# A change to a kernel

A Trainium2 kernel in raw Bass. Each change is traced through the code before it is run; then its result is given, and at the end why.

## The inputs

From the reference program:

~~~python
D_MODEL = 1024
BATCH = 1
SEQ = 256
DEPTH = 2
HEAD_DIM = 64
NA_HEADS = 8
DIFF_HEADS = 4
GQA_Q_HEADS = 8
GQA_KV_HEADS = 2
BRANCH_WIDTH = 512
N_BRANCHES = 3
D_FF = 2816
GRID_W = 64
NA_WIN_ROWS = 8
NA_WIN_COLS = 16
WINDOW = 128
BLOCK = 128
T5_BUCKETS = 32
T5_MAX_DIST = 128
T5_HEADS = DIFF_HEADS + GQA_Q_HEADS
NEG_INF = -1e30
EPS = 1e-6
PROJ_SPLITS = (
    NA_HEADS * HEAD_DIM, NA_HEADS * HEAD_DIM, NA_HEADS * HEAD_DIM,
    DIFF_HEADS * 2 * HEAD_DIM, DIFF_HEADS * 2 * HEAD_DIM, DIFF_HEADS * 2 * HEAD_DIM,
    GQA_Q_HEADS * HEAD_DIM, GQA_KV_HEADS * HEAD_DIM, GQA_KV_HEADS * HEAD_DIM,
)
W_IN_COLS = sum(PROJ_SPLITS)
PROJ_OFFSETS = tuple(sum(PROJ_SPLITS[:i + 1]) for i in range(len(PROJ_SPLITS) - 1))
CHUNK = 64
N_MEM = 256
N_A_LAYERS = DEPTH // 2
N_B_LAYERS = DEPTH - N_A_LAYERS
MAIN_WIDTH = 3 * D_MODEL // 4
MEM_WIDTH = D_MODEL // 4
MIX_WIDTH = MAIN_WIDTH + MEM_WIDTH
HG_HEAD_DIM = 128
HG_HEADS = MAIN_WIDTH // HG_HEAD_DIM
MEM_HEADS = 4
def setup_inputs(seed=0):
    out = dict(first_inputs(seed))
    for name, value in second_inputs(seed + 1).items():
        if name != "x":
            out[name + "_2"] = value
    return out
def setup_inputs(seed=0):
    import zlib
    import numpy as np
    out = dict(_drawn_inputs(seed))
    spreads = {}
    factors = {'b_gate': 8.0,
     'na_rpb': 3.627,
     'diff_subln_g': 3.693,
     'gqa_sink': 8.0,
     'ffn1_norm_2': 4.724,
     'mix_norm_2': 3.891,
     'mem_norm_2': 8.0,
     'mem_q_gain_2': 8.0,
     'mem_k_gain_2': 8.0,
     'hgrn_o_gain_2': 5.566,
     'fox_q_gain_2': 25.037,
     'kv_norm_2': 8.0,
     'fox_f_bias_2': 5.952,
     'fox_k_gain_2': 21.96,
     'ffn2_norm_2': 5.561}
    for name, (base, spread) in spreads.items():
        noise = np.random.default_rng([zlib.crc32(name.encode()), seed]).standard_normal(out[name].shape)
        drawn = base * np.exp(spread * noise) if base else spread * noise
        out[name] = __import__('jax').numpy.asarray(drawn.astype(out[name].dtype))
    for name, factor in factors.items():
        out[name] = (out[name] * factor).astype(out[name].dtype)
    return out
~~~

## The kernel

This version passes the check below. Parts that the changes do not touch are left out, as marked.

~~~python
import math
from contextlib import ExitStack
import numpy as np
import concourse.bass as bass
from concourse import mybir
F32 = mybir.dt.float32
F32R = mybir.dt.float32r
ALU = mybir.AluOpType
ACT = mybir.ActivationFunctionType
AX_X = mybir.AxisListType.X
P = 128
D_MODEL = 1024
SEQ = 256
DEPTH = 2
D_FF = 2816
KT = D_MODEL // P
FT = D_FF // P
TT = SEQ // P
HD = 64
EPS = 1e-6
SCALE = HD ** -0.5
NEG = -1e30
GRID_W = 64
RING = 4
# ... lines 25 to 27 left out
C_ID, C_BLK, C_PRE, C_ONE, C_NAM, C_SEG, C_LEFT, C_HM, C_CAUS, C_HOT, C_GM, C_END = np.cumsum(
    [0, P, P, P, P, GRID_W, 7 * P, P, 8 * P, TT * SEQ, 512, 512]).tolist()
R_NORM, R_FINAL, R_FFN1, R_MIX, R_MEM, R_KV, R_FFN2 = 0, 48, 56, 72, 88, 104, 112
R_BG, R_LB, R_HG, R_SUB, R_MQ, R_MK, R_FQ, R_FK, R_FB = 0, 48, 54, 55, 57, 59, 61, 62, 63
# ... lines 32 to 74 left out
        self.fill = [0] * 8
        self.o = 0
        self.link = 0
    def use(self, bank):
        self.fill[bank] += 1
        return self.fill[bank]
# ... lines 81 to 89 left out
def mixed_transformer(nc, A, C, out):
    def k_tiles(w):
        return w.rearrange("(k p) n -> p k n", p=P)
    ffn_w = [(A["ffn_w_gate"][l, j], A["ffn_w_up"][l, j], A["ffn_w_down"][l, j])
# ... lines 94 to 111 stand in the diff
                 + [("gqa", 8 + j, 8 * P + (j // 2) * HD) for j in range(4)])
    MIX_STEPS = [7, 8, 10, 11, 13, 15, 16, 18, 19, 21, 22, 24, 25, 26]
# ... lines 114 to 117 left out
    t5_tab = nc.dram_tensor("t5_tab", [12, 512], F32).ap()
    rpb_tab = nc.dram_tensor("rpb_tab", [DEPTH, 120, P], F32).ap()
    with ExitStack() as ctx:
        def sb(name, shape, dt=F32):
            return ctx.enter_context(nc.sbuf_tensor(name, shape, dt))
        def sem(name):
            return ctx.enter_context(nc.semaphore(name))
# ... lines 125 to 129 left out
        xT = sb("xT", [P, KT, SEQ])
        sq = sb("sq", [P, KT, SEQ])
        h = sb("h", [P, KT, 2 * SEQ], F32R)
        rstd = sb("rstd", [P, SEQ])
        accT = sb("accT", [P, 2, 2, SEQ])
        cst = sb("cst", [P, C_SEG])
        rows = sb("rows", [P, 2, P])
        cols = sb("cols", [P, 2, P])
# ... lines 138 to 160 left out
        K = 1024
# ... lines 162 to 169 left out
        kdup = at("kdup", 24 * K, [P, 2, SEQ])
# ... lines 171 to 174 left out
        biasr = at("biasr", 71 * K, [P, 4, 3 * P])
# ... lines 176 to 186 left out
        hcst = at("hcst", 48 * K, [P, 16 * P])
# ... lines 188 to 199 left out
        fz = at("fz", 80 * K, [P, 4, SEQ])
        fln = at("fln", 84 * K, [P, TT, P])
        fdn = at("fdn", 85 * K, [P, TT, 12])
        caus = at("caus", 85 * K + 256, [P, TT, SEQ])
        ps = ctx.enter_context(nc.psum_tensor("ps", [P, 8, 512], F32))
        ident, blk, pre, one = (cst[:, c:c + P] for c in (C_ID, C_BLK, C_PRE, C_ONE))
        gain = lambda tile, row: cols[:, tile, row:row + 1]
        hcs = lambda c: c - C_SEG
        raw_in = [sem(f"raw_in{i}") for i in range(RING)]
        hi_done, lo_done = sem("hi_done"), sem("lo_done")
# ... lines 210 to 221 stand in the diff
        y_hi, y_lo = sem("y_hi"), sem("y_lo")
        gate_done = sem("gate_done")
        qn_sq, qn_rs, qn_done = sem("qn_sq"), sem("qn_rs"), sem("qn_done")
        f_gate, lf_done = sem("f_gate"), sem("lf_done")
        hx_ready, hs_ready, ho_sq, ho_rs, ho_n, hx_copied = (sem(x) for x in (
            "hx_ready", "hs_ready", "ho_sq", "ho_rs", "ho_n", "hx_copied"))
        bias_in = [sem(f"bias_in{i}") for i in range(4)]
        bias_masked = sem("bias_masked")
        nat_in = [sem("nat_in0"), sem("nat_in1")]
        cst_in, hot_in, vec_in, hcst_in, tab_out = sem("cst_in"), sem("hot_in"), sem("vec_in"), sem("hcst_in"), sem("tab_out")
        zeroed, small_in, small_exp, small_done, nat_turned, t5_done = (sem(x) for x in (
# ... lines 233 to 239 stand in the diff
                (0, R_FINAL, 0, A["final_g"].rearrange("(k p) -> k p", p=P)),
                (0, R_FFN1, 0, A["ffn1_norm_2"].rearrange("l (k p) -> (l k) p", p=P)),
                (0, R_MIX, 0, A["mix_norm_2"].rearrange("l (k p) -> (l k) p", p=P)),
# ... lines 243 to 314 left out
        def _(pool):
# ... lines 316 to 326 left out
            pool.dma_start(sinkc[:, :, :], bass.AP(A["gqa_sink"].tensor, 0, [[0, P], [8, DEPTH], [1, 8]])).then_inc(vec_in, 16)
            for l in range(DEPTH):
                pool.dma_start(rpbp[0:120, l, 48:79], A["na_rpb"][l].rearrange("h r c -> (h r) c")).then_inc(small_in, 16)
            pool.wait_ge(small_in, 16 * DEPTH)
            pool.dma_start(rpb_tab.rearrange("l r c -> r l c"), rpbp[0:120, :, :]).then_inc(tab_out, 16)
# ... lines 332 to 376 stand in the diff
            mm = nc.tensor.matmul
            def fill(b):
# ... lines 379 to 384 stand in the diff
                if not isinstance(e, int) or e >= 2:
                    pe.wait_ge(acc_free, e - 1)
            def product(dst, r, col, rhs, first, last):
                mm(dst, whi[:, r, col:col + P], rhs, start=first, stop=False, skip_group_check=True)
                return mm(dst[:, 0:SEQ], wlo[:, r, col:col + P], rhs[:, 0:SEQ], start=False, stop=last,
                          skip_group_check=True)
# ... lines 391 to 400 stand in the diff
                    elif mid:
                        mid()
            def h_in(k):
                if k % 2 == 0:
                    pe.wait_ge(h_lo, 4 * (n.h - 1) + k // 2 + 1)
# ... lines 406 to 466 left out
            for kind, *arg in PLAN:
                if kind == "load":
# ... lines 469 to 472 left out
                    for j in range(4):
                        for k in (2 * j, 2 * j + 1):
                            for t in range(TT):
                                last = nc.tensor.transpose(ps[:, 4 + j, (k % 2) * SEQ + t * P:(k % 2) * SEQ + (t + 1) * P],
                                                           natl[:, arg[0], t, k * P:(k + 1) * P], ident)
# ... lines 478 to 497 stand in the diff
                    n.g += 2
# ... lines 499 to 531 stand in the diff
                            for kk in range(4):
                                k = 4 * (s % 6) + kk if s < 5 else 4 * (s - 6) + kk
# ... lines 534 to 541 stand in the diff
                    n.x += 4
                elif kind == "mix":
# ... lines 544 to 741 left out
        def _(act_e):
            n = Place()
            fn = nc.scalar.activation
            guard = [None, None]
            def split(g, gr):
                if isinstance(g, int) and g >= TOTAL:
                    return
                act_e.wait_ge(raw_in[gr % RING], 4 * g + (16 - 4 * (gr % RING)))
# ... lines 750 to 767 stand in the diff
                    fn(d, src, ACT.Ln, bias=epsc[:, 0:1], scale=1.0 / width).then_inc(drained[b], 1)
                for b in drains:
                    act_e.wait_ge(drained[b], n.fill[b])
                fn(dst, dst, ACT.Exp, scale=-0.5).then_inc(done, 1)
# ... lines 772 to 829 left out
            for kind, *arg in PLAN:
# ... lines 831 to 848 stand in the diff
                elif kind == "mem":
# ... lines 850 to 858 left out
                elif kind == "ffn":
# ... lines 860 to 885 left out
                    n.e += FT
                    n.c += FT
# ... lines 888 to 907 stand in the diff
                    l = arg[0]
                    mid, end = unit_steps(MIX_UNITS, Lmix, PTmix, ymix, lambda k: k)
                    for s in range(27):
# ... lines 911 to 914 left out
                            rows_out(vnat[:, :, v * P:v * P + m], ps[:, 6, 0:TT * m].rearrange("p (t n) -> p t n", t=TT))
# ... lines 916 to 927 stand in the diff
                            end(MIX_STEPS.index(s))
# ... lines 929 to 933 left out
                elif kind == "branch":
                    Lw = Lmix[:, 0].rearrange("p c a n -> p (c a n)")
                    for s in range(6):
# ... lines 937 to 943 left out
                        if s == 2:
                            act_e.wait_ge(ho_n, n.o)
                            fn(ymix[:, 4:8, 0:SEQ], sq[:, 4:8, :], ACT.Copy).then_inc(y_hi, 1)
                        if s >= 4:
                            act_e.wait_ge(hf_ready, 4 * n.h + 2 * (s - 4) + 2)
                            j = 4 * (s - 4)
                            fn(h[:, j:j + 4, 0:SEQ], gates[:, 8 + j:12 + j, :], ACT.Copy).then_inc(h_hi, 2)
                    n.g += 6
                    n.e += 6
                    n.h += 1
                elif kind == "out":
                    for s in range(4):
# ... lines 956 to 961 stand in the diff
                    n.x += 4
                elif kind == "hgrn":
# ... lines 964 to 1094 left out
        def _(dve):
            n = Place()
            v = nc.vector
            def link(ins):
                n.link += 1
                ins.then_inc(dve_link, 1)
                dve.wait_ge(dve_link, n.link)
            def split(g, gr):
                if isinstance(g, int) and g >= TOTAL:
                    return
                dve.wait_ge(hi_done, g + 1)
                v.tensor_tensor(wlo[:, gr % RING, :], raw[:, gr % RING, :], whi[:, gr % RING, :].bitcast(F32), ALU.subtract)\
# ... lines 1107 to 1115 stand in the diff
                dve.wait_ge(qn_rs, n.q)
                v.scalar_tensor_tensor(dst, dst, g_col, qn[:, :, :], ALU.mult, ALU.mult).then_inc(qn_done, 1)
# ... lines 1118 to 1120 left out
            def unit_steps(units, L, y, ytile, layer=0):
# ... lines 1122 to 1170 left out
                def end(k):
# ... lines 1172 to 1191 left out
                    if 0 <= k - 2 < len(units) and units[k - 2][0] != "diff":
                        n.y_hi += 1
                        dve.wait_ge(y_hi, n.y_hi)
                        yt = y[:, ytile(k - 2), :]
                        if units[k - 2][0] == "fox":
                            v.tensor_tensor(yt[:, SEQ:], sq[:, k - 2, :], yt[:, 0:SEQ].bitcast(F32), ALU.subtract).then_inc(y_lo, 1)
                        else:
# ... lines 1199 to 1205 stand in the diff
            link(v.tensor_copy(cols[:, :, :].rearrange("p a n -> p (a n)"), ps[:, 4, 0:SEQ]))
            dve.wait_ge(filled[5], 1)
            v.tensor_tensor(t5s[0:12, :], ps[0:12, 5, :], hot[0:12, 512:1024], ALU.add).then_inc(t5_done, 1)
            lam4 = lamp[:, :, :, :].rearrange("p l (a b) n -> p l a b n", b=2)
            for l in range(DEPTH):
                link(v.tensor_tensor(lam4[:, l, :, 0, :], lam4[:, l, :, 0, :], lam4[:, l, :, 1, :], ALU.mult))
                link(v.tensor_reduce(lamw[:, l, 0:2], lam4[:, l, :, 0, :], AX_X, ALU.add))
# ... lines 1213 to 1218 stand in the diff
            link(v.reciprocal(lbc[:, 2, :], lbc[:, 1, :]))
            link(v.tensor_tensor(lbc[:, 1, :], lbc[:, 1, :], lbc[:, 2, :], ALU.mult))
# ... lines 1221 to 1231 left out
            for kind, *arg in PLAN:
                if kind == "load":
                    for j in range(4):
                        dve.wait_ge(nat_turned, n.x + j + 1)
                        if n.x:
                            dve.wait_ge(h_lo, 4 * n.h)
                        v.tensor_copy(xT[:, 2 * j:2 * j + 2, :].rearrange("p a n -> p (a n)"), ps[:, 4 + j, :]).then_inc(x_ready, 1)
                    n.x += 4
                elif kind == "stats":
# ... lines 1241 to 1260 stand in the diff
                    for k in range(KT):
                        ins = v.scalar_tensor_tensor(xT[:, k, :], xT[:, k, :], gain(0, R_FINAL + k), rstd[:, :], ALU.mult, ALU.mult)
                        if k % 2:
                            ins.then_inc(x_ready, 1)
                    n.x += 4
                elif kind == "mem":
# ... lines 1267 to 1272 left out
                    n.e += 2
# ... lines 1274 to 1285 stand in the diff
                        dve.wait_ge(act_hi, q0 + i + 1)
                        a_t = act[:, bass.ds(2 * i, 2), :]
                        v.tensor_tensor(a_t[:, :, SEQ:], b1, a_t[:, :, 0:SEQ].bitcast(F32), ALU.subtract).then_inc(act_lo, 1)
# ... lines 1289 to 1316 stand in the diff
                    l = arg[0]
                    mid, end = unit_steps(MIX_UNITS, Lmix, ymix, lambda k: k, l)
                    for s in range(27):
# ... lines 1320 to 1334 left out
                        elif s == 14:
                            dve.wait_ge(acc_copied, c + 1)
                            dve.wait_ge(filled[6], n.fill[6])
                            b = 2 * (e % 2)
                            for g_ in range(2):
                                src = slice(HD * g_, HD * g_ + HD)
# ... lines 1341 to 1347 stand in the diff
                            n.post += 1
                            dve.wait_ge(z_post, n.post)
# ... lines 1350 to 1358 left out
                elif kind == "branch":
                    Lw = Lmix[:, 0].rearrange("p c a n -> p (c a n)")
                    d4 = sq[:, 4:8, :].rearrange("p a n -> p (a n)")
                    for s in range(6):
# ... lines 1363 to 1379 left out
                        v.tensor_tensor(gt, ps[:, b:b + 2, :].rearrange("p b (a n) -> p (b a) n", a=2), gt, ALU.mult)\
                            .then_inc(acc_free, 1)
                        if s >= 2:
                            dve.wait_ge(acc_free, n.e + s + 1)
                            g0_ = gates[:, j:j + 4, :]
                            if i == 2:
                                link(v.tensor_tensor(g0_, g0_, gt, ALU.add))
                            else:
                                v.tensor_tensor(gt, g0_, gt, ALU.add).then_inc(hf_ready, 2)
                                dve.wait_ge(h_hi, 4 * n.h + 2 * (s - 4) + 2)
                                v.tensor_tensor(h[:, j:j + 4, SEQ:], gt, h[:, j:j + 4, 0:SEQ].bitcast(F32), ALU.subtract)\
                                    .then_inc(h_lo, 2)
                    n.g += 6
                    n.e += 6
                    n.h += 1
                elif kind == "out":
                    for s in range(4):
# ... lines 1397 to 1406 stand in the diff
                    n.x += 4
                elif kind == "hgrn":
# ... lines 1409 to 1504 left out
                elif kind == "kv":
                    for s in range(7):
# ... lines 1507 to 1510 left out
                        if s < 3:
                            add_up(fk[:, 2 * s:2 * s + 2, :], c, e, e)
                        elif s < 6:
# ... lines 1514 to 1521 stand in the diff
                    n.c += 7
                elif kind == "kvpost":
                    for j in range(3):
                        qk_norm(fk[:, 2 * j:2 * j + 2, :], gain(1, R_FK))
                    v.tensor_scalar(fz[:, 0, :], fz[:, 0, :], gain(1, R_FB), None, ALU.add).then_inc(fz_ready, 1)
# ... lines 1527 to 1608 left out
~~~

## The check

Each version is built for the chip and then run in the instruction-level simulator with its race detector on. The run must end, and the outputs must be finite and agree with the reference within bounds. A version can fail by a data race, a semaphore race, a deadlock, NaN or inf, wrong values, a read of memory that it has not written, or a refusal by the build. The simulator fills memory that was never written with NaN and refuses most reads of bytes that still belong to an earlier tile. The race detector takes semaphore waits and drains, with what follows from them, as order. Queue order serves between TensorE's matmuls and transposes, except in the row-tile case below; on another engine it does not order a compute instruction's write after an earlier compute instruction's read, whatever the distance. It also counts as data races, when nothing orders them, two engines on one PSUM bank and 32-partition quadrant, reads included; two matmuls from different row tiles of one tiling mode into one bank and quadrant; and two Pool instructions in which different Q7 cores both read or both write the same 16 partitions, the cores being counted from each operand's start partition. A wait on an engine's compute instruction covers its earlier compute instructions. Most reads of SBUF or PSUM bytes last written under another tensor's name are refused, padding included.

## Change 1, to the kernel above

~~~diff
--- before.py
+++ after.py
@@ -94,18 +94,19 @@
              for l in range(DEPTH) for j in range(2)]
     ffn_w += [(A[j + "_w_gate_2"][l], A[j + "_w_up_2"][l], A[j + "_w_down_2"][l])
               for l in range(DEPTH) for j in ("ffn1", "ffn2")]
-    PLAN = [("load", 0), ("stats",), ("norm", 0, R_MEM), ("mem", 0), ("norm", 0, R_MEM + KT), ("mem", 1), ("load", 1)]
+    PLAN = [("load", 0), ("stats",), ("norm", R_MEM), ("mem", 0), ("norm", R_MEM + KT), ("mem", 1), ("load", 1)]
     for l in range(DEPTH):
-        PLAN += [("stats",), ("norm", 0, R_NORM + 24 * l), ("ffn", 2 * l),
-                 ("stats",), ("norm", 0, R_NORM + 24 * l + 8), ("mix", l), ("branch", l), ("out", l),
-                 ("stats",), ("norm", 0, R_NORM + 24 * l + 16), ("ffn", 2 * l + 1)]
-    PLAN += [("stats",), ("final",),
-             ("stats",), ("norm", 0, R_FFN1), ("ffn", 4),
-             ("stats",), ("norm", 0, R_MIX), ("hgrn",), ("out", 2),
-             ("stats",), ("norm", 0, R_FFN2), ("ffn", 5),
-             ("stats",), ("norm", 0, R_KV), ("kv",), ("norm", 0, R_FFN1 + KT), ("kvpost",), ("ffn", 6),
-             ("stats",), ("norm", 0, R_MIX + KT), ("fox",), ("out", 3),
-             ("stats",), ("norm", 0, R_FFN2 + KT), ("ffn", 7), ("store",)]
+        g = R_NORM + 24 * l
+        PLAN += [("stats",)] + ([("normed",)] if l else [("norm", g)]) + [("ffn", 2 * l, g + 8)]
+        PLAN += [("stats",), ("normed",), ("mix", l), ("branch", l), ("out", l, g + 16)]
+        PLAN += [("stats",), ("normed",), ("ffn", 2 * l + 1, None if l else g + 24)]
+    PLAN += [("stats", "now"), ("final",),
+             ("stats",), ("norm", R_FFN1), ("ffn", 4, R_MIX),
+             ("stats",), ("normed",), ("hgrn",), ("out", 2, R_FFN2),
+             ("stats",), ("normed",), ("ffn", 5, R_KV),
+             ("stats",), ("normed",), ("kv",), ("norm", R_FFN1 + KT), ("kvpost",), ("ffn", 6, R_MIX + KT),
+             ("stats",), ("normed",), ("fox",), ("out", 3, R_FFN2 + KT),
+             ("stats",), ("normed",), ("ffn", 7, None), ("store",)]
     SLOTS = {"mem": 2, "ffn": FFN_SLOTS, "mix": 27, "branch": 6, "out": 4, "hgrn": 13, "kv": 7, "fox": 7}
     TOTAL = sum(SLOTS.get(p[0], 0) for p in PLAN)
     MIX_UNITS = ([("na", j, j * P) for j in range(4)] + [("diff", 4 + j, (4 + j) * P) for j in range(4)]
@@ -210,12 +211,12 @@
         slot_done = sem("slot_done")
         acc_copied, acc_free = sem("acc_copied"), sem("acc_free")
         z_post = sem("z_post")
-        x_ready, sq_ready = sem("x_ready"), sem("sq_ready")
+        x_ready, summed, pool_link = sem("x_ready"), sem("summed"), sem("pool_link")
         sum_done, rstd_ready = sem("sum_done"), sem("rstd_ready")
         hf_ready, h_hi, h_lo = sem("hf_ready"), sem("h_hi"), sem("h_lo")
         silu_done, up_ready, prod_ready = sem("silu_done"), sem("up_ready"), sem("prod_ready")
         act_hi, act_lo = sem("act_hi"), sem("act_lo")
-        down_done, down_copied = sem("down_done"), sem("down_copied")
+        down_done = sem("down_done")
         filled = [sem(f"filled{i}") for i in range(8)]
         drained = [sem(f"drained{i}") for i in range(8)]
         l_ready, p_exp, p_ready = sem("l_ready"), sem("p_exp"), sem("p_ready")
@@ -233,7 +234,7 @@
             "zeroed", "small_in", "small_exp", "small_done", "nat_turned", "t5_done"))
         lb_ready, fz_ready, fz_log, fl_ready = sem("lb_ready"), sem("fz_ready"), sem("fz_log"), sem("fl_ready")
         o_ready = sem("o_ready")
-        act_link, dve_link, pool_link = sem("act_link"), sem("dve_link"), sem("pool_link")
+        act_link, dve_link = sem("act_link"), sem("dve_link")
         out_sem = sem("out_sem")
         block = ctx.enter_context(nc.Block())
         vecs = [(0, R_NORM, 0, A["norm_g"].rearrange("l j (k p) -> (l j k) p", p=P)),
@@ -332,45 +333,62 @@
             pool.wait_ge(t5_done, 1)
             pool.dma_start(t5_tab, t5s[0:12, :]).then_inc(tab_out, 16)
             pool.wait_ge(tab_out, 32)
-            n_bias, n_in, n_masked = 0, [0] * 4, 0
+            n_bias, n_in = 0, [0] * 4
             freed = []
-            for l in range(DEPTH):
-                s = 24 * l
-                for u, (kind, j, _) in enumerate(MIX_UNITS):
-                    for c in range(1 if kind == "diff" else 2):
-                        r = n_bias % 4
-                        if n_bias >= 4:
-                            pool.wait_ge(l_ready, freed[n_bias - 4])
-                        dst = biasr[:, r, :]
-                        if n_bias == 0:
-                            pool.wait_ge(slot_done, 4)
-                        if kind == "na":
-                            for b in range(2):
-                                row = (2 * j + c) * 15 + 4 + b
-                                src = bass.AP(rpb_tab.tensor, (l * 120 + row) * P, [[1, GRID_W], [P, 6], [1, GRID_W]])
-                                pool.dma_start(biasr[b * 64:b * 64 + 64, r, :].rearrange("p (i k) -> p i k", i=6), src)\
-                                    .then_inc(bias_in[r], 16)
-                            n_in[r] += 32
-                            pool.wait_ge(bias_in[r], n_in[r])
-                            tile = dst.rearrange("p (i k) -> p i k", i=6)
-                            mask = cst[:, C_NAM:C_NAM + GRID_W]
-                            nc.gpsimd.tensor_tensor(tile, tile, bass.AP(mask.tensor, mask.offset, [mask.ap[0], [0, 6], [1, GRID_W]]),
-                                                    ALU.add).then_inc(bias_masked, 1)
+            def link(ins):
+                n.link += 1
+                ins.then_inc(pool_link, 1)
+                pool.wait_ge(pool_link, n.link)
+            tt = nc.gpsimd.tensor_tensor
+            for kind, *arg in PLAN:
+                if kind in ("load", "ffn", "out", "final"):
+                    n.x += 4
+                if kind == "stats":
+                    square, total = sq[:, 0:2, :], sq[:, 2:4, :]
+                    for j in range(4):
+                        pool.wait_ge(x_ready, n.x - 3 + j)
+                        x2 = xT[:, 2 * j:2 * j + 2, :]
+                        if j == 0:
+                            link(tt(total, x2, x2, ALU.mult))
                         else:
-                            head = j - 4 if kind == "diff" else 4 + 2 * (j - 8) + c
-                            src = bass.AP(t5_tab.tensor, head * 512, [[1, P], [1, 3 * P]])
-                            pool.dma_start(dst, src).then_inc(bias_in[r], 16)
-                            n_in[r] += 16
-                        n_bias += 1
-                        freed.append(s + 2 * u + (2 if kind == "diff" else c + 1))
-            before, g = {}, 0
-            for kind, *arg in PLAN:
-                before[(kind, *arg)] = g
-                g += SLOTS.get(kind, 0)
-            pool.wait_ge(slot_done, before["ffn", 3])
-            pool.dma_start(hcst[:, :], C[:, C_SEG:C_CAUS]).then_inc(hcst_in, 16)
-            pool.wait_ge(slot_done, before["ffn", 5])
-            pool.dma_start(caus[:, :, :], C[:, C_CAUS:C_HOT].rearrange("p (a n) -> p a n", a=TT)).then_inc(hcst_in, 16)
+                            link(tt(square, x2, x2, ALU.mult))
+                            link(tt(total, total, square, ALU.add))
+                    tt(sq[:, 2, :], sq[:, 2, :], sq[:, 3, :], ALU.add).then_inc(sum_done, 1)
+                elif kind == "mix":
+                    l = arg[0]
+                    s = 24 * l
+                    for u, (what, j, _) in enumerate(MIX_UNITS):
+                        for c in range(1 if what == "diff" else 2):
+                            r = n_bias % 4
+                            if n_bias >= 4:
+                                pool.wait_ge(l_ready, freed[n_bias - 4])
+                            dst = biasr[:, r, :]
+                            if what == "na":
+                                for b in range(2):
+                                    row = (2 * j + c) * 15 + 4 + b
+                                    src = bass.AP(rpb_tab.tensor, (l * 120 + row) * P, [[1, GRID_W], [P, 6], [1, GRID_W]])
+                                    pool.dma_start(biasr[b * 64:b * 64 + 64, r, :].rearrange("p (i k) -> p i k", i=6), src)\
+                                        .then_inc(bias_in[r], 16)
+                                n_in[r] += 32
+                                pool.wait_ge(bias_in[r], n_in[r])
+                                tile = dst.rearrange("p (i k) -> p i k", i=6)
+                                mask = cst[:, C_NAM:C_NAM + GRID_W]
+                                tt(tile, tile, bass.AP(mask.tensor, mask.offset, [mask.ap[0], [0, 6], [1, GRID_W]]), ALU.add)\
+                                    .then_inc(bias_masked, 1)
+                            else:
+                                head = j - 4 if what == "diff" else 4 + 2 * (j - 8) + c
+                                src = bass.AP(t5_tab.tensor, head * 512, [[1, P], [1, 3 * P]])
+                                pool.dma_start(dst, src).then_inc(bias_in[r], 16)
+                                n_in[r] += 16
+                            n_bias += 1
+                            freed.append(s + 2 * u + (2 if what == "diff" else c + 1))
+                elif (kind, *arg[:1]) == ("ffn", 3):
+                    pool.wait_ge(slot_done, n.g)
+                    pool.dma_start(hcst[:, :], C[:, C_SEG:C_CAUS]).then_inc(hcst_in, 16)
+                elif (kind, *arg[:1]) == ("ffn", 5):
+                    pool.wait_ge(slot_done, n.g)
+                    pool.dma_start(caus[:, :, :], C[:, C_CAUS:C_HOT].rearrange("p (a n) -> p a n", a=TT)).then_inc(hcst_in, 16)
+                n.g += SLOTS.get(kind, 0)
         @block.tensor
         def _(pe):
             n = Place()
@@ -379,6 +397,12 @@
                 if n.fill[b]:
                     pe.wait_ge(drained[b], n.fill[b])
                 n.use(b)
+            stats_due = []
+            def statistics():
+                fill(4)
+                n.n += 1
+                pe.wait_ge(sum_done, n.n)
+                mm(ps[:, 4, 0:SEQ], one, sq[:, 2, :], start=True, stop=True).then_inc(filled[4], 1)
             def weights(g):
                 pe.wait_ge(lo_done, g + 1)
             def acc_bank(e):
@@ -391,10 +415,18 @@
             def slot(g, gr, e, er, rhs, nts=(0, 1), mid=None, waits=None):
                 weights(g)
                 acc_bank(e)
+                if waits and len(nts) == 2:
+                    for k in range(KT):
+                        waits(k)
+                        for nt in nts:
+                            last = product(ps[:, 2 * (er % 2) + nt, :], gr % RING, k * SEQ + nt * P, rhs[:, k, :], k == 0, k == KT - 1)
+                    last.then_inc(slot_done, 1)
+                    if stats_due:
+                        stats_due.pop()
+                        statistics()
+                    return
                 for nt in nts:
                     for k in range(KT):
-                        if waits and nt == nts[0]:
-                            waits(k)
                         last = product(ps[:, 2 * (er % 2) + nt, :], gr % RING, k * SEQ + nt * P, rhs[:, k, :], k == 0, k == KT - 1)
                     if nt == nts[-1]:
                         last.then_inc(slot_done, 1)
@@ -478,20 +510,17 @@
                         last.then_inc(nat_turned, 1)
                     n.x += 4
                 elif kind == "stats":
-                    fill(4)
-                    for k in range(KT):
-                        if k % 2 == 0:
-                            pe.wait_ge(sq_ready, 4 * n.n + k // 2 + 1)
-                        last = mm(ps[:, 4, 0:SEQ], one, sq[:, k, :], start=k == 0, stop=k == KT - 1)
-                    last.then_inc(filled[4], 1)
-                    n.n += 1
+                    if arg:
+                        statistics()
+                    else:
+                        stats_due.append(1)
                 elif kind == "final":
                     n.x += 4
-                elif kind == "norm":
+                elif kind in ("norm", "normed"):
                     n.h += 1
                 elif kind == "mem":
                     for s in range(2):
-                        slot(n.g + s, n.g + s, n.e + s, n.e + s, h, waits=h_in)
+                        slot(n.g + s, n.g + s, n.e + s, n.e + s, h, waits=h_in if s == 0 else None)
                     pe.wait_ge(acc_free, n.e + 2)
                     turn_rows(sq[:, 0:2, :], 2)
                     qk_norm()
@@ -499,33 +528,41 @@
                     n.e += 2
                 elif kind == "ffn":
                     for m in range(2):
-                        slot(n.g + m, n.g + m, n.e + m, n.e + m, h, waits=h_in)
+                        slot(n.g + m, n.g + m, n.e + m, n.e + m, h, waits=h_in if m == 0 else None)
                     def pair(i, j):
                         for m in range(2):
                             slot(n.g + 2 + 2 * i + m, n.g + 2 + 2 * j + m, n.e + 2 + 2 * i + m, n.e + m, h)
                     ring_loop(pe, FT // 2 - 1, pair)
                     n.g += FT
                     n.e += FT
-                    for b in range(4, 8):
-                        if n.fill[b]:
-                            pe.wait_ge(drained[b], n.fill[b])
+                    def down(nt):
+                        return ps[:, 2 * ((n.e + nt // 2) % 2) + nt % 2 if nt < 4 else nt, :]
                     for s in range(FT // 2):
                         weights(n.g + s)
                         r = (n.g + s) % RING
-                        if s == 5:
+                        if s == 0:
+                            for m in range(2):
+                                pe.wait_ge(acc_free, n.e - 1 + m)
+                                for k in range(4):
+                                    if m == 0 and k % 2 == 0:
+                                        pe.wait_ge(act_lo, FT // 2 * n.f + k // 2 + 1)
+                                    for nt in (2 * m, 2 * m + 1):
+                                        last = product(down(nt), r, k * 512 + nt * P, act[:, k, :], k == 0, False)
+                        elif s == 5:
                             pe.wait_ge(act_lo, FT // 2 * (n.f + 1))
+                            for b in range(4, 8):
+                                if n.fill[b]:
+                                    pe.wait_ge(drained[b], n.fill[b])
                             for nt in range(KT):
-                                if nt == 4:
-                                    pe.wait_ge(acc_free, n.e)
                                 for kk in range(2):
-                                    last = product(ps[:, (4 + nt) % 8, :], r, kk * D_MODEL + nt * P, act[:, 20 + kk, :],
+                                    last = product(down(nt), r, kk * D_MODEL + nt * P, act[:, 20 + kk, :],
                                                    nt >= 4 and kk == 0, nt < 4 and kk == 1)
                                 if nt in (1, 3):
                                     last.then_inc(down_done, 1)
                         elif s == 10:
                             for nt in range(4):
                                 for kk in range(4):
-                                    last = product(ps[:, nt, :], r, kk * 512 + nt * P, act[:, 16 + kk, :], False, kk == 3)
+                                    last = product(down(4 + nt), r, kk * 512 + nt * P, act[:, 16 + kk, :], False, kk == 3)
                                 if nt == 1:
                                     last.then_inc(down_done, 1)
                         else:
@@ -534,8 +571,7 @@
                                 if s < 5 and k % 2 == 0:
                                     pe.wait_ge(act_lo, FT // 2 * n.f + k // 2 + 1)
                                 for nt in range(4):
-                                    last = product(ps[:, nt + (4 if s < 5 else 0), :], r, kk * 512 + nt * P, act[:, k, :],
-                                                   s < 5 and k == 0, False)
+                                    last = product(down(nt + (0 if s < 5 else 4)), r, kk * 512 + nt * P, act[:, k, :], False, False)
                         last.then_inc(slot_done, 1)
                     n.g += FT // 2
                     n.f += 1
@@ -750,18 +786,28 @@
                 if not isinstance(g, int) or g >= RING:
                     act_e.wait_ge(slot_done, g - (RING - 1))
                 fn(whi[:, gr % RING, :], raw[:, gr % RING, :], ACT.Copy).then_inc(hi_done, 1)
-            def copy_out(g, c, e, er, bias=None, only=None):
+            stats_due = []
+            def statistics():
+                n.use(4)
+                n.n += 1
+                rsqrt(rstd[:, :], [(rstd[:, :], ps[:, 4, 0:SEQ])], D_MODEL, [4], rstd_ready)
+            def norm_pair(j, row):
+                act_e.wait_ge(x_ready, n.x + j + 1)
+                for k in (2 * j, 2 * j + 1):
+                    last = fn(h[:, k, 0:SEQ], xT[:, k, :], ACT.Copy, scale=gain(0, row + k))
+                last.then_inc(h_hi, 1)
+            def copy_out(g, c, e, er, only=None):
                 if guard[c % 2]:
                     act_e.wait_ge(*guard[c % 2])
                 act_e.wait_ge(slot_done, g + 1)
                 b = 2 * (er % 2)
-                if bias is not None:
-                    fn(accT[:, c % 2, 0, :], ps[:, b, SEQ:], ACT.Identity, bias=bias[0])
-                    fn(accT[:, c % 2, 1, :], ps[:, b + 1, SEQ:], ACT.Identity, bias=bias[1]).then_inc(acc_copied, 1)
-                elif only is not None:
+                if only is not None:
                     fn(accT[:, c % 2, only, :], ps[:, b + only, SEQ:], ACT.Copy).then_inc(acc_copied, 1)
                 else:
                     fn(accT[:, c % 2, :, :], ps[:, b:b + 2, SEQ:], ACT.Copy).then_inc(acc_copied, 1)
+                if stats_due:
+                    stats_due.pop()
+                    statistics()
             def rsqrt(dst, srcs, width, drains, done):
                 for b, (d, src) in zip(drains, srcs):
                     act_e.wait_ge(filled[b], n.fill[b])
@@ -831,18 +877,19 @@
                 if kind == "load":
                     n.x += 4
                 elif kind == "stats":
+                    if arg:
+                        statistics()
+                    else:
+                        stats_due.append(1)
+                elif kind == "norm":
                     if n.g:
                         act_e.wait_ge(slot_done, n.g)
+                    n.x -= 4
                     for j in range(4):
-                        act_e.wait_ge(x_ready, n.x - 3 + j)
-                        fn(sq[:, 2 * j:2 * j + 2, :], xT[:, 2 * j:2 * j + 2, :], ACT.Square).then_inc(sq_ready, 1)
-                    n.use(4)
-                    n.n += 1
-                    rsqrt(rstd[:, :], [(rstd[:, :], ps[:, 4, 0:SEQ])], D_MODEL, [4], rstd_ready)
-                elif kind == "norm":
-                    for j in range(4):
-                        act_e.wait_ge(hf_ready, 4 * n.h + j + 1)
-                        fn(h[:, 2 * j:2 * j + 2, 0:SEQ], sq[:, 2 * j:2 * j + 2, :], ACT.Copy).then_inc(h_hi, 1)
+                        norm_pair(j, arg[0])
+                    n.x += 4
+                    n.h += 1
+                elif kind == "normed":
                     n.h += 1
                 elif kind == "final":
                     n.x += 4
@@ -888,20 +935,10 @@
                     n.f += 1
                     for s in range(FT // 2):
                         split(n.g + s + AHEAD, n.g + s + AHEAD)
-                        if s in (5, 10):
-                            for m in range(2):
-                                j = 2 * (s // 10) + m
-                                if j == 0:
-                                    act_e.wait_ge(act_lo, FT // 2 * n.f)
-                                elif j >= 2:
-                                    act_e.wait_ge(x_ready, n.x + j - 1)
-                                if j == 3:
-                                    act_e.wait_ge(slot_done, n.g + s + 1)
-                                else:
-                                    act_e.wait_ge(down_done, 3 * (n.f - 1) + j + 1)
-                                b = (4, 6, 0, 2)[j]
-                                fn(accT[:, m], ps[:, b:b + 2, SEQ:], ACT.Copy, scale=0.5).then_inc(down_copied, 1)
-                    guard[:] = [(x_ready, n.x + 3), (x_ready, n.x + 4)]
+                        if s in (5, 10) and arg[1] is not None:
+                            for j in (s // 5 * 2 - 2, s // 5 * 2 - 1):
+                                norm_pair(j, arg[1])
+                    guard[:] = [(act_lo, FT // 2 * n.f)] * 2
                     n.g += FT // 2
                     n.x += 4
                 elif kind == "mix":
@@ -916,12 +953,14 @@
                         if s in MIX_STEPS:
                             mid(MIX_STEPS.index(s))
                         c = n.c + s
-                        bias = [gain(1, R_BG + 24 * l + 2 * (s - 15) + i) for i in range(2)] if s >= 15 else None
-                        copy_out(n.g + s, c, n.e + s, n.e + s, bias)
+                        copy_out(n.g + s, c, n.e + s, n.e + s)
                         guard[c % 2] = (acc_free, n.e + s + 1)
                         if s >= 15:
                             act_e.wait_ge(acc_free, n.e + s + 1)
-                            fn(accT[:, c % 2], accT[:, c % 2], ACT.Tanh, scale=0.5).then_inc(z_post, 1)
+                            for i in range(2):
+                                last = fn(accT[:, c % 2, i, :], accT[:, c % 2, i, :], ACT.Tanh, scale=0.5,
+                                          bias=gain(1, R_BG + 24 * l + 2 * (s - 15) + i))
+                            last.then_inc(z_post, 1)
                             n.post += 1
                             guard[c % 2] = (gate_done, n.post)
                         if s in MIX_STEPS:
@@ -956,6 +995,12 @@
                         split(n.g + s + AHEAD, n.g + s + AHEAD)
                         copy_out(n.g + s, n.c + s, n.e + s, n.e + s)
                         guard[(n.c + s) % 2] = (x_ready, n.x + s + 1)
+                        if arg[0] >= 2:
+                            norm_pair(s, arg[1])
+                    if arg[0] < 2:
+                        act_e.wait_ge(slot_done, n.g + 4)
+                        for j in range(4):
+                            norm_pair(j, arg[1])
                     n.g += 4
                     n.e += 4
                     n.c += 4
@@ -1107,9 +1152,26 @@
                     .then_inc(lo_done, 1)
             def acc(er):
                 return ps[:, 2 * (er % 2):2 * (er % 2) + 2, 0:SEQ]
-            def add_up(dst, c, e, er):
+            def add_up(dst, c, e, er, cr=None, scaled=True, k=None):
                 dve.wait_ge(acc_copied, c + 1)
-                v.tensor_tensor(dst, acc(er), accT[:, (c if isinstance(c, int) else 0) % 2], ALU.add).then_inc(acc_free, 1)
+                ins = v.tensor_tensor(dst, acc(er), accT[:, (c if cr is None else cr) % 2], ALU.add)
+                if not scaled:
+                    ins.then_inc(acc_free, 1)
+                    return
+                ins.then_inc(summed, 1)
+                if k is None:
+                    n.v += 1
+                    k = n.v
+                dve.wait_ge(summed, k)
+                dve.wait_ge(rstd_ready, n.n)
+                v.tensor_tensor(dst, dst, rstd2, ALU.mult).then_inc(acc_free, 1)
+            rstd2 = bass.AP(rstd[:, :].tensor, rstd[:, :].offset, [rstd[:, :].ap[0], [0, 2], [1, SEQ]])
+            def norm_pair(j, row):
+                dve.wait_ge(h_hi, 4 * n.h + j + 1)
+                for k in (2 * j, 2 * j + 1):
+                    last = v.scalar_tensor_tensor(h[:, k, SEQ:], xT[:, k, :], gain(0, row + k), h[:, k, 0:SEQ].bitcast(F32),
+                                                  ALU.mult, ALU.subtract)
+                last.then_inc(h_lo, 1)
             def qk_norm(dst, g_col):
                 n.q += 1
                 n.use(7)
@@ -1199,7 +1261,7 @@
                             v.tensor_tensor(yt[:, SEQ:], ps[:, 7, 0:SEQ], yt[:, 0:SEQ].bitcast(F32), ALU.subtract)\
                                 .then_inc(drained[7], 1)
                 return mid, end
-            n.bias, n.masked, n.bias_in, n.y_hi = 0, 0, [0] * 4, 0
+            n.bias, n.masked, n.bias_in, n.y_hi, n.v = 0, 0, [0] * 4, 0, 0
             n.use(4)
             n.use(5)
             dve.wait_ge(filled[4], 1)
@@ -1213,6 +1275,8 @@
                 lam_init = 0.8 - 0.6 * math.exp(-0.3 * l)
                 link(v.tensor_scalar(gain(1, R_SUB + l), gain(1, R_SUB + l), 1.0 - lam_init, None, ALU.mult))
             link(v.tensor_scalar(sinkc[:, :, :], sinkc[:, :, :], -1.0, None, ALU.mult))
+            halves = cols[:, 1, R_BG:R_BG + 48]
+            link(v.tensor_scalar(halves, halves, 0.5, None, ALU.mult))
             lb = cols[:, 1, R_LB:R_LB + 6]
             v.tensor_tensor(lbc[:, 0, :], lb, lb, ALU.subtract).then_inc(lb_ready, 1)
             dve.wait_ge(small_exp, 1)
@@ -1241,20 +1305,10 @@
                     n.use(4)
                     n.n += 1
                 elif kind == "norm":
-                    dve.wait_ge(rstd_ready, n.n)
-                    if n.g:
-                        dve.wait_ge(slot_done, n.g)
-                    if n.fill[6]:
-                        dve.wait_ge(filled[6], n.fill[6])
-                    for k in range(KT):
-                        ins = v.scalar_tensor_tensor(sq[:, k, :], xT[:, k, :], gain(arg[0], arg[1] + k), rstd[:, :], ALU.mult, ALU.mult)
-                        if k % 2:
-                            ins.then_inc(hf_ready, 1)
                     for j in range(4):
-                        dve.wait_ge(h_hi, 4 * n.h + j + 1)
-                        ht = h[:, 2 * j:2 * j + 2, :]
-                        v.tensor_tensor(ht[:, :, SEQ:], sq[:, 2 * j:2 * j + 2, :], ht[:, :, 0:SEQ].bitcast(F32), ALU.subtract)\
-                            .then_inc(h_lo, 1)
+                        norm_pair(j, arg[0])
+                    n.h += 1
+                elif kind == "normed":
                     n.h += 1
                 elif kind == "final":
                     dve.wait_ge(rstd_ready, n.n)
@@ -1274,12 +1328,13 @@
                     n.c += 2
                 elif kind == "ffn":
                     q0 = FT // 2 * n.f
+                    b0, b1 = accT[:, n.c % 2], accT[:, (n.c + 1) % 2]
+                    def gate_sums(i):
+                        add_up(b0, n.c + 2 * i, None, n.e, n.c, k=n.v + 2 * i + 1)
                     def pair(i, j):
-                        g, gr, e, er, c = n.g + 2 * i, n.g + 2 * j, n.e + 2 * i, n.e, n.c
-                        b0, b1 = accT[:, c % 2], accT[:, (c + 1) % 2]
-                        dve.wait_ge(acc_copied, n.c + 2 * i + 2)
-                        v.tensor_tensor(b1, acc(er + 1), b1, ALU.add).then_inc(acc_free, 1)
-                        dve.wait_ge(acc_free, e + 2)
+                        g, gr = n.g + 2 * i, n.g + 2 * j
+                        add_up(b1, n.c + 2 * i + 1, None, n.e + 1, n.c + 1, k=n.v + 2 * i + 2)
+                        dve.wait_ge(acc_free, n.e + 2 * i + 2)
                         dve.wait_ge(silu_done, q0 + i + 1)
                         v.tensor_tensor(b1, b0, b1, ALU.mult).then_inc(prod_ready, 1)
                         split(g + 1 + AHEAD, gr + 1 + AHEAD)
@@ -1289,28 +1344,31 @@
                         if not isinstance(i, int) or i < FT // 2 - 1:
                             gate_sums(i + 1)
                             split(g + 2 + AHEAD, gr + 2 + AHEAD)
-                    def gate_sums(i):
-                        b0 = accT[:, n.c % 2]
-                        dve.wait_ge(acc_copied, n.c + 2 * i + 1)
-                        v.tensor_tensor(b0, acc(n.e), b0, ALU.add).then_inc(acc_free, 1)
                     split(n.g + AHEAD, n.g + AHEAD)
                     gate_sums(0)
                     ring_loop(dve, FT // 2, pair)
                     n.g += FT
                     n.e += FT
                     n.c += FT
+                    n.v += FT
                     n.f += 1
                     for s in range(FT // 2):
                         split(n.g + s + AHEAD, n.g + s + AHEAD)
                         if s in (5, 10):
-                            for m in range(2):
-                                j = 2 * (s // 10) + m
-                                dve.wait_ge(down_copied, 4 * (n.f - 1) + j + 1)
-                                b = (4, 6, 0, 2)[j]
+                            pair = (s // 5 * 2 - 2, s // 5 * 2 - 1)
+                            for j in pair:
+                                if j < 3:
+                                    dve.wait_ge(down_done, 3 * (n.f - 1) + j + 1)
+                                else:
+                                    dve.wait_ge(slot_done, n.g + s + 1)
+                                b = 2 * ((n.e + j) % 2) if j < 2 else 2 * j
                                 x2 = xT[:, 2 * j:2 * j + 2, :]
-                                link(v.tensor_tensor(accT[:, m], accT[:, m], x2, ALU.add))
-                                v.scalar_tensor_tensor(x2, ps[:, b:b + 2, 0:SEQ], 0.5, accT[:, m], ALU.mult, ALU.add)\
-                                    .then_inc(x_ready, 1)
+                                t = accT[:, j % 2]
+                                link(v.scalar_tensor_tensor(t, ps[:, b:b + 2, SEQ:], 0.5, x2, ALU.mult, ALU.add))
+                                v.scalar_tensor_tensor(x2, ps[:, b:b + 2, 0:SEQ], 0.5, t, ALU.mult, ALU.add).then_inc(x_ready, 1)
+                            if arg[1] is not None:
+                                for j in pair:
+                                    norm_pair(j, arg[1])
                     n.g += FT // 2
                     n.x += 4
                 elif kind == "mix":
@@ -1341,7 +1399,9 @@
                                 for half in range(2):
                                     v.tensor_tensor(kdup[HD * half:HD * half + HD, g_, :], ps[src, b, 0:SEQ],
                                                     accT[src, c % 2, 0, :], ALU.add)
-                            v.tensor_tensor(sq[:, 0, :], ps[:, b + 1, 0:SEQ], accT[:, c % 2, 1, :], ALU.add).then_inc(acc_free, 1)
+                            link(v.tensor_tensor(sq[:, 0, :], ps[:, b + 1, 0:SEQ], accT[:, c % 2, 1, :], ALU.add))
+                            v.tensor_tensor(kdup[:, :, :], kdup[:, :, :], rstd2, ALU.mult)
+                            v.tensor_tensor(sq[:, 0, :], sq[:, 0, :], rstd[:, :], ALU.mult).then_inc(acc_free, 1)
                         else:
                             t = accT[:, c % 2]
                             add_up(t, c, e, e)
@@ -1397,10 +1457,15 @@
                         split(n.g + s + AHEAD, n.g + s + AHEAD)
                         c, e = n.c + s, n.e + s
                         t = accT[:, c % 2]
-                        add_up(t, c, e, e)
+                        add_up(t, c, e, e, scaled=False)
                         dve.wait_ge(acc_free, e + 1)
                         x2 = xT[:, 2 * s:2 * s + 2, :]
                         v.tensor_tensor(x2, x2, t, ALU.add).then_inc(x_ready, 1)
+                        if arg[0] >= 2:
+                            norm_pair(s, arg[1])
+                    if arg[0] < 2:
+                        for j in range(4):
+                            norm_pair(j, arg[1])
                     n.g += 4
                     n.e += 4
                     n.c += 4
@@ -1514,8 +1579,8 @@
                             add_up(sq[:, 2 * (s - 3):2 * (s - 3) + 2, :], c, e, e)
                         else:
                             dve.wait_ge(acc_copied, c + 1)
-                            v.tensor_tensor(fz[:, 0, :], ps[:, 2 * (e % 2) + 1, 0:SEQ], accT[:, c % 2, 1, :], ALU.add)\
-                                .then_inc(acc_free, 1)
+                            link(v.tensor_tensor(fz[:, 0, :], ps[:, 2 * (e % 2) + 1, 0:SEQ], accT[:, c % 2, 1, :], ALU.add))
+                            v.tensor_tensor(fz[:, 0, :], fz[:, 0, :], rstd[:, :], ALU.mult).then_inc(acc_free, 1)
                     n.use(6)
                     n.g += 7
                     n.e += 7
~~~

### Trace

1. Hunks in order.
   - PLAN: rows replace tile+row; "normed" entries; ffn/out carry the next norm row; one "stats" marked "now".
   - Semaphores: `summed` added, `sq_ready` and `down_copied` removed, `pool_link` moved.
   - Pool: sums squares into sq[:,0:4]; bias and constant DMAs move into a PLAN walk.
   - PE: `statistics` on bank 4, k-outer first slot, down banks renamed.
   - ACT: `norm_pair`, deferred `statistics`, no gate bias in `copy_out`, new ffn guard.
   - DVE: `add_up` scales by rstd, `norm_pair`, halved gate biases, down update without ACT copies, s==14 and kv s==6 scaled by hand.

2. Pool squares. j=0: `link(tt(total, x2, x2, ALU.mult))`. For j=1..3 the square and the add are both linked, and the last add increments `sum_done`. Every read-after-write is waited on. Operands are SBUF, start at partition 0 and have equal shapes, so no Q7 core crosses another's partitions. Can the next statistic overwrite sq[:,2] while PE reads it? It waits on new `x_ready`; DVE sent that after scaled sums that waited `rstd_ready`, which ACT sends after `filled[4]`. For "now", `final` itself waits `rstd_ready`. Ordered.

3. Other users of sq. The removed norm waited on `filled[6]` and `slot_done`. In mem 1, DVE again writes tiles that PE turned in mem 0; `add_up` first waits `acc_copied`, which follows a mem 1 `slot_done`, queued on PE after those transposes. After mix and branch, Pool's first `x_ready` from out follows an out slot, hence all earlier PE reads. Closed by the printed chain.

4. Bank 4. `fill(4)` waits `drained[4]`, then `sum_done`. After an ffn, DVE reads banks 4,5 for j=2, before `x_ready` n.x+3; Pool's sum needs all four. In ffn, the down products first write banks 4-7 at s=5, behind the moved `drained` waits. No conflict. PE runs `statistics` after the first k-outer slot and ACT at its first `copy_out`; PE needs nothing from that ACT step, so no cycle forms.

5. h counters. First norm: ACT sets n.x 4→0 and waits `x_ready` 1..4; DVE waits `h_hi` 1..4 and sends `h_lo` 1..4; PE has n.h=1 and waits 1..4. Branch adds 4 in two increments and n.h by one; out then produces four more against that n.h, and "normed" adds one. ffn l=0 index 1 gets g+24, which serves layer 1's first ffn; ffn 3 and ffn 7 get None and are followed by final and store. The counts match.

6. Overwriting h. In out with arg<2, h is the branch product, and ACT waits `slot_done` n.g+4 before writing it. In ffn, pairs 0,1 are written at s=5 after `x_ready`, which follows `down_done`, behind all gate and up slots on PE. "norm" keeps `slot_done` n.g. DVE's half follows `h_hi`, so it inherits these.

7. Down banks, n.e even example: down(0..3)=0,1,2,3. s=0, m=0 waits `acc_free` n.e-1 (sum n.e-2 gone); m=1 waits n.e. k=0 starts each bank. s=1..4 take k=4..19; s=5 takes 20,21, stops banks 0-3 and starts 4-7; s=6..9 take k=0..15; s=10 takes 16..19. `down_done` rises 2 at s=5 and 1 at s=10, matching 3*(n.f-1)+j+1 for j=0,1,2; j=3 waits `slot_done`. DVE's bank formula 2*((n.e+j)%2), then 2*j, gives the same banks. The next phase rewrites banks 0-3 under stale `acc_free` counts: does it race DVE? With a carried norm, `h_in(0)` waits for `norm_pair(0)`, which DVE issues after both j=0 and j=1 updates. With None, the later norm gives the same order.

8. ACT's guard fell from `x_ready` to `act_lo`, although DVE still uses accT as t in the down update. The next `copy_out` waits `slot_done`; that slot waited all four `h_lo`, after every t read. Among DVE's own steps, j=1's `link` covers j=0's read of t before j=2 rewrites it; j=2's covers j=1's. No race.

9. `summed`. Outside ffn n.v increases by one per scaled call. In ffn, i=0 uses n.v+1 and n.v+2; i=5 uses n.v+11 and n.v+12; i=10 uses n.v+21 and n.v+22, and then n.v += 22. The waits meet the exact increments, all from DVE. `acc_free` is now on the scaled result, so later silu and product waits see final data. rstd2 is [P,2(step 0),256], matching [P,2,256].

10. s==14: the link on the sq add completes after the earlier kdup adds, so both multiplies see finished sums; the last carries `acc_free`. kv s==6 is linked likewise. rstd was already waited on by earlier `add_up` calls.

11. Values. Per-token rstd commutes with the projection; gain stays in h, and out uses `scaled=False`. The gate was tanh(0.5*(z+b)); now it is 0.5*z plus a bias of b/2, with all 48 rows halved once, in line with the Trainium skill's ScalarE page on scale and bias. `copy_out` loses its bias, so b is counted once.

12. Pool ordering. biasr drops `slot_done` 4, but mix 0 follows a stats that needed ffn 0's x. `n.g` at ffn 3 and ffn 5 equals the old totals. The last biases wait only on `l_ready` from within the same mix; no cycle.

13. Hidden lines: Pool's `n`, earlier `pool_link` use, mix's slot calls (the k-outer path skips `mid`), and ACT's ffn loop around `copy_out`. No verdict can rest on them.

14. No fault found in the printed lines. The riskiest access is accT and banks 0-3 being reused after ffn on old counts; `pe.wait_ge(h_lo, ...)` in the first slot closes it. The forecast is a pass, with residual risk in the hidden callers.

Verdict before the run: it passes the check (chance of passing: 75 in 100).

### Result

The version deadlocked.

~~~text
DeadlockException: Deadlock detected!
simulate(): machine quiescent with 41 timeline(s) still parked — deadlock:
  core 0 I-1005: parked on SemWait { wait: SyncWait { sync_type: semaphore, id: 110, ant_name: Some("x_ready"), wait_mode: sem_ge_imm, wait_value: Some(13), wait_reg: None }, receive_overhead_ns: 35 }
  core 0 I-12294: parked on SemWait { wait: SyncWait { sync_type: semaphore, id: 115, ant_name: Some("hf_ready"), wait_mode: sem_ge_imm, wait_value: Some(18), wait_reg: None }, receive_overhead_ns: 4 }
  core 0 I-15371: parked on SemWait { wait: SyncWait { sync_type: semaphore, id: 116, ant_name: Some("h_hi"), wait_mode: sem_ge_imm, wait_value: Some(18), wait_reg: None }, receive_overhead_ns: 11 }
  core 0 I-18065: parked on SemWait { wait: SyncWait { sync_type: semaphore, id: 106, ant_name: Some("slot_done"), wait_mode: sem_ge_reg, wait_value: None, wait_reg: Some("SP_tmp_248") }, receive_overhead_ns: 0 }
  core 0 I-3634: parked on SemWait { wait: SyncWait { sync_type: semaphore, id: 117, ant_name: Some("h_lo"), wait_mode: sem_ge_imm, wait_value: Some(17), wait_reg: None }, receive_overhead_ns: 29 }
[cut]
~~~

## Trying a fix

The cut message shows ACT's branch parked on `hf_ready` at 18, which is `4 * n.h + 2 * (s - 4) + 2` with n.h=4 and s=4: two mem norms, one for ffn 0 and one for mix 0. Formerly each norm gave `hf_ready` four counts. The change deletes the norm's `ins.then_inc(hf_ready, 1)`, leaving in print only the branch's two increments of 2, so the count reaches 4 at most before `out`. Step 5 checked only h counters. DVE then lacks `h_hi` 18, PE lacks `h_lo` 17, and Pool waits for `x_ready` 13, which out 0 supplies; the `slot_done` wait is likely a weight load behind PE. The wait must count branches alone: `4 * arg[0]` is 0 or 4. `h_hi` and `h_lo` are still raised by every norm and keep `4 * n.h`. No other printed wait names `hf_ready`.

~~~diff
--- before.py
+++ after.py
@@ -985,5 +985,5 @@
                             fn(ymix[:, 4:8, 0:SEQ], sq[:, 4:8, :], ACT.Copy).then_inc(y_hi, 1)
                         if s >= 4:
-                            act_e.wait_ge(hf_ready, 4 * n.h + 2 * (s - 4) + 2)
+                            act_e.wait_ge(hf_ready, 4 * arg[0] + 2 * (s - 4) + 2)
                             j = 4 * (s - 4)
                             fn(h[:, j:j + 4, 0:SEQ], gates[:, 8 + j:12 + j, :], ACT.Copy).then_inc(h_hi, 2)
~~~

Branch 0 now waits for 2 and 4, branch 1 for 6 and 8, exactly what DVE has sent after each product; a product of the other layer cannot satisfy them. ACT then gives `h_hi` 18 and 20, DVE gives `h_lo`, and `out` can run. The patch adds no buffer or increment. The risk is what the deadlock hid: carried norms in `out`, the "now" statistics, hgrn, kv and fox, whose lines are partly left out. Chance of passing: 80 in 100.

The patched version passed the check.

The run confirms the patch in the simulator; the patched version was not run on a chip. The patch cures the fault: each target equals the branch increments due by then, and no overlap or part of the change is given up. No other printed wait needs mending. "Step 5 checked only h counters" is false: it also checked the rows passed to ffn, `g+24` and None. That the `slot_done` wait is a weight load was a guess at left-out lines.

## Why change 1 failed

The deciding rule is arithmetic in the code: a wait for at least a count is never met when that count lies above the present value plus all increments that can still come. Before the change each norm's four increments kept `hf_ready` at 4 * n.h on entry to branch, which is what protected the unchanged wait. A chip would hang too (not run); the Trainium skill's page on debugging hangs lists unsatisfiable semaphore waits as a cause.

The trace in hindsight. Step 5 failed. It said "Branch adds 4 in two increments and n.h by one" and "The counts match", counting what branch sends to `h_hi` and `h_lo` without asking whether branch's own wait could pass. Step 1 listed `sq_ready` and `down_copied` as removed but not the increment of `hf_ready` deleted with the DVE norm block, and no later step mentions `hf_ready`.

Step 14 therefore had no basis for "No fault found in the printed lines". Step 4's cycle check covered only the statistics, and its "PE needs nothing from that ACT step" is false: the step sends `rstd_ready`, which a scaled `add_up` on DVE waits for before it raises `acc_free`, and PE's later slots wait for `acc_free`. That chain closes no cycle, because PE issues the statistics matmul before those slots. Recounting the `h_lo`, `down_done` and `summed` figures of steps 5, 7 and 9 turns up no error, and the patched version passed with those counts untouched.

To carry over. When a change deletes a block that increments a semaphore which stays declared, find every remaining wait on it, unchanged lines included, and recount its target against the increments left.
